# A change to a kernel

A Trainium2 kernel in Tile. Each change is traced through the code before it is run; then its result is given, and at the end why.

## The inputs

From the reference program:

~~~python
D_MODEL = 1024
BATCH = 1
SEQ = 256
DEPTH = 2
HEAD_DIM = 64
MOBA_HEADS = 8
MOBA_BLOCK = 256
MOBA_TOPK = 3
SB_HEADS = 8
MLA_HEADS = 8
MLA_Q_LORA = 256
MLA_KV_LORA = 128
MLA_NOPE = 64
MLA_ROPE = 32
MLA_V = 64
MLA_QK = MLA_NOPE + MLA_ROPE
ROPE_THETA = 500000.0
PARTIAL_ROT = HEAD_DIM // 4
Q_BLOCK = 128
D_FF = 2816
N_BRANCH = 3
BRANCH_W = 512
N_SUB = 3
EPS = 1e-6
MOBA_W = MOBA_HEADS * HEAD_DIM
SB_W = SB_HEADS * HEAD_DIM
SPLIT_1 = 3 * MOBA_W
SPLIT_2 = SPLIT_1 + 3 * SB_W
SPLIT_3 = SPLIT_2 + MLA_Q_LORA
SPLIT_4 = SPLIT_3 + MLA_KV_LORA
SPLIT_5 = SPLIT_4 + MLA_ROPE
N_IN = SPLIT_5 + N_BRANCH * D_MODEL
kernel_name = 'hybrid_moba_stickbreak_mla_macaron'
_drawn_inputs = setup_inputs
def setup_inputs(seed: int = 0) -> dict:
    key = jax.random.key(seed)
    ks = jax.random.split(key, 20)
    f32 = jnp.float32
    nrm = lambda k, shape, fan: jax.random.normal(k, shape, f32) * fan ** -0.5
    return {
        'x': jax.random.normal(ks[0], (BATCH, SEQ, D_MODEL), f32),
        'c': jax.random.normal(ks[1], (BATCH, D_MODEL), f32),
        'ada_w': 0.2 * nrm(ks[2], (DEPTH, D_MODEL, N_SUB * 3 * D_MODEL), D_MODEL),
        'ada_b': 0.01 * jax.random.normal(ks[3], (DEPTH, N_SUB * 3 * D_MODEL), f32),
        'norm_pre': 1.0 + 0.05 * jax.random.normal(ks[4], (DEPTH, N_SUB, D_MODEL), f32),
        'norm_post': 1.0 + 0.05 * jax.random.normal(ks[5], (DEPTH, N_SUB, D_MODEL), f32),
        'ffn_w_gate': nrm(ks[6], (DEPTH, 2, D_MODEL, D_FF), D_MODEL),
        'ffn_w_up': nrm(ks[7], (DEPTH, 2, D_MODEL, D_FF), D_MODEL),
        'ffn_w_down': nrm(ks[8], (DEPTH, 2, D_FF, D_MODEL), D_FF),
        'mix_w_in': nrm(ks[9], (DEPTH, D_MODEL, N_IN), D_MODEL),
        'mix_b_gate': 0.1 * jax.random.normal(ks[10], (DEPTH, N_BRANCH, D_MODEL), f32),
        'mla_q_norm': 1.0 + 0.05 * jax.random.normal(ks[11], (DEPTH, MLA_Q_LORA), f32),
        'mla_w_uq': nrm(ks[12], (DEPTH, MLA_Q_LORA, MLA_HEADS * MLA_QK), MLA_Q_LORA),
        'mla_kv_norm': 1.0 + 0.05 * jax.random.normal(ks[13], (DEPTH, MLA_KV_LORA), f32),
        'mla_w_ukv': nrm(ks[14], (DEPTH, MLA_KV_LORA, MLA_HEADS * (MLA_NOPE + MLA_V)), MLA_KV_LORA),
        'mix_w_branch': nrm(ks[15], (DEPTH, N_BRANCH, BRANCH_W, D_MODEL), BRANCH_W),
        'mix_w_out': nrm(ks[16], (DEPTH, D_MODEL, D_MODEL), D_MODEL),
    }
def setup_inputs(seed=0):
    import zlib
    import numpy as np
    out = dict(_drawn_inputs(seed))
    spreads = {}
    factors = {'mla_q_norm': 4.768}
    for name, (base, spread) in spreads.items():
        noise = np.random.default_rng([zlib.crc32(name.encode()), seed]).standard_normal(out[name].shape)
        drawn = base * np.exp(spread * noise) if base else spread * noise
        out[name] = __import__('jax').numpy.asarray(drawn.astype(out[name].dtype))
    for name, factor in factors.items():
        out[name] = (out[name] * factor).astype(out[name].dtype)
    return out
~~~

## The kernel

This version passes the check below.

~~~python
import math
from contextlib import ExitStack
import numpy as np
import concourse.bass as bass
import concourse.tile as tile
from concourse import mybir
from concourse._compat import with_exitstack
from concourse.masks import make_identity
F32 = mybir.dt.float32
F32R = mybir.dt.float32r
BF = mybir.dt.bfloat16
AF = mybir.ActivationFunctionType
OP = mybir.AluOpType
AX = mybir.AxisListType
D = 1024
S = 256
DFF = 2816
KC = D // 128
EPS = 1e-6
NEG = -1e30
@with_exitstack
def trunk(ctx, tc, x, c, vecs, ada_w, w_gate, w_up, w_down, w_in, w_uq, w_ukv, w_branch, w_out, rope, out):
    nc = tc.nc
    depth = ada_w.shape[0]
    PSUM = bass.MemoryType.PSUM
    const = ctx.enter_context(tc.tile_pool(name="const", bufs=1))
    res = ctx.enter_context(tc.tile_pool(name="res", bufs=1))
    rawp = ctx.enter_context(tc.tile_pool(name="rawp", bufs=2))
    hip = ctx.enter_context(tc.tile_pool(name="hip", bufs=6))
    lop = ctx.enter_context(tc.tile_pool(name="lop", bufs=6))
    adap = ctx.enter_context(tc.tile_pool(name="adap", bufs=2))
    small = ctx.enter_context(tc.tile_pool(name="small", bufs=2))
    psum = ctx.enter_context(tc.tile_pool(name="psum", bufs=1, space=PSUM))
    def ps(cols=S, rows=128, kind="lin"):
        t = psum.tile([128, 512], F32, name=kind, bufs={"lin": 4, "att": 3, "sum": 1}[kind])
        return t[:rows, :cols]
    ident = const.tile([128, 128], F32, name="ident")
    make_identity(nc, ident)
    identb = const.tile([128, 128], BF, name="identb")
    nc.vector.tensor_copy(identb, ident)
    onesn = {}
    for n in (D, 256, 128):
        onesn[n] = const.tile([128, 1], F32, name=f"ones{n}")
        nc.vector.memset(onesn[n], 1.0 / n)
    epst = const.tile([128, 1], F32, name="epst")
    nc.vector.memset(epst, EPS)
    scr_stack = ExitStack()
    scr = scr_stack.enter_context(tc.tile_pool(name="scr", bufs=1))
    zf = scr.tile([128, 128], F32, name="zf")
    nc.gpsimd.memset(zf, 0.0)
    mf = scr.tile([128, 128], F32, name="mf")
    nc.gpsimd.affine_select(out=mf, in_=zf, compare_op=OP.is_ge, fill=NEG, base=0,
                            pattern=[[-1, 128]], channel_multiplier=1)
    mask_qk = const.tile([128, 128], BF, name="mask_qk")
    nc.vector.tensor_copy(mask_qk, mf)
    mf2 = scr.tile([128, 128], F32, name="mf2")
    nc.gpsimd.affine_select(out=mf2, in_=zf, compare_op=OP.is_gt, fill=NEG, base=0,
                            pattern=[[1, 128]], channel_multiplier=-1)
    mask_kq = const.tile([128, 128], BF, name="mask_kq")
    nc.vector.tensor_copy(mask_kq, mf2)
    negones = const.tile([128, 128], F32, name="negones")
    nc.gpsimd.memset(negones, -1.0)
    negtri = const.tile([128, 128], F32, name="negtri")
    nc.gpsimd.affine_select(out=negtri, in_=negones, compare_op=OP.is_ge, fill=0.0, base=0,
                            pattern=[[-1, 128]], channel_multiplier=1)
    def table_after(name, *behind):
        with ExitStack() as es:
            for ins in behind:
                es.enter_context(tc.issue_after(ins.ins))
            nc.scalar.preload_act_table_set(name)
    LOG_EXP = "natural_log_exp_and_others"
    SQRT = "sqrt_and_others"
    nvec = [depth * 24, depth * 72, depth * 24, depth * 24, depth * 2, depth]
    vt = const.tile([128, sum(nvec)], F32, name="vecs")
    gpre, adab, gpost, bgate, qng, kvng = [vt[:, sum(nvec[:i]):sum(nvec[:i + 1])] for i in range(len(nvec))]
    adab = adab.rearrange("p (l n) -> p l n", l=depth)
    ropet = const.tile([128, 4, S], F32, name="ropet")
    xTt = res.tile([128, KC, S], F32, name="xT")
    xT = [xTt[:, k, :] for k in range(KC)]
    cb = const.tile([128, D], F32, name="cb")
    crow = scr.tile([1, D], F32, name="crow")
    one = scr.tile([1, 128], F32, name="one")
    nc.vector.memset(one, 1.0)
    nc.sync.dma_start(crow, c)
    for k in range(0, KC, 2):
        nc.sync.dma_start(xTt[:, k:k + 2, :], x[:, k:k + 2, :])
    nc.sync.dma_start(vt, vecs)
    for i in range(0, D, 512):
        p = ps(512)
        nc.tensor.matmul(p, one, crow[:, i:i + 512], start=True, stop=True)
        silu = nc.scalar.activation(cb[:, i:i + 512], p, AF.Silu)
    table_after(SQRT, silu)
    scr_stack.close()
    modc = const.tile([128, depth, 9, KC], F32, name="modc")
    def ada_dot(raw, l, i, k):
        nc.vector.scalar_tensor_tensor(raw, raw, 1.0, cb, op0=OP.mult, op1=OP.mult, accum_out=modc[:, l, i, k:k + 1])
    ada_todo = [(l, i, k) for l in range(depth) for i in range(9) for k in range(KC)][2 * KC:]
    ada_pos = [0]
    anchor = []
    def ada_until(l, s, part):
        n = min(24 * (3 * l + s) + int(24 * part), len(ada_todo))
        while ada_pos[0] < n:
            al, i, k = ada_todo[ada_pos[0]]
            raw = adap.tile([128, D], F32, name="ada")
            nc.sync.dma_start(raw, ada_w[al, i * D + k * 128:i * D + k * 128 + 128, :])
            with tc.issue_after(anchor[-1].ins):
                ada_dot(raw, al, i, k)
            if k == KC - 1:
                nc.vector.tensor_add(modc[:, al, i, :], modc[:, al, i, :], adab[:, al, i * KC:i * KC + KC])
            ada_pos[0] += 1
    hold = []
    def wsplit(src, kc, ncols, into=None, raws=None):
        step = max(1, min(kc, 1024 // ncols))
        src = src.rearrange("(k p) n -> p k n", p=128)
        if raws is None:
            raw = rawp.tile([128, kc, ncols], F32, name="raw")
            nc.sync.dma_start(raw, src)
            raws = [raw[:, a:min(kc, a + step), :] for a in range(0, kc, step)]
        else:
            for i, raw in enumerate(raws):
                nc.sync.dma_start(raw, src[:, i * step:(i + 1) * step, :])
        parts = []
        for a in range(0, kc, step):
            b = min(kc, a + step)
            if into is None:
                hi = hip.tile([128, b - a, ncols], F32R, name="whi")
                lo = lop.tile([128, b - a, ncols], F32R, name="wlo")
            else:
                hi, lo = [t[:, a:b, :] for t in into]
            with ExitStack() as es:
                for ins in hold:
                    es.enter_context(tc.issue_after(ins.ins))
                nc.scalar.copy(hi, raws[a // step])
                nc.vector.tensor_sub(lo, raws[a // step], hi.bitcast(F32))
            parts.append((hi, lo))
        return lambda i, k, cols=slice(None): parts[k // step][i][:, k % step, cols]
    def mm3(o, whi, wlo, ahi, alo, start, stop):
        nc.tensor.matmul(o, whi, ahi, start=start, stop=False)
        nc.tensor.matmul(o, whi, alo, start=False, stop=False)
        nc.tensor.matmul(o, wlo, ahi, start=False, stop=stop)
    def lin(o, w, wk, cols, act, ak, nk, start, stop):
        for k in range(nk):
            mm3(o, w(0, wk + k, cols), w(1, wk + k, cols), act(0, ak + k), act(1, ak + k),
                start and k == 0, stop and k == nk - 1)
    def mean_of(sqs, n, ahead=False, kind="sum"):
        t = ps(512, kind=kind)
        st = t[:, 0:2]
        for i, sq in enumerate(sqs):
            with tc.high_priority(offset=2000 if ahead and i == len(sqs) - 1 else 0):
                for h in range(2):
                    nc.tensor.matmul(st[:, h:h + 1], sq[:, h * 128:(h + 1) * 128], onesn[n],
                                     start=(i == 0 and h == 0), stop=(i == len(sqs) - 1), skip_group_check=True)
        return t
    def rstd_from(t, ahead=False):
        st = t[:, 0:2]
        with tc.high_priority(offset=2000 if ahead else 0):
            rs = small.tile([128, 2], F32, name="rs")
            ins = nc.scalar.activation(rs, st, AF.Sqrt, bias=epst)
            nc.vector.reciprocal(rs, rs)
            bc = t[:, 256:512]
            for h in range(2):
                nc.tensor.matmul(bc[:, h * 128:(h + 1) * 128], rs[:, h:h + 1].to_broadcast([128, 128]), ident,
                                 start=True, stop=True, skip_group_check=True)
        return bc, ins
    def rstd_of(sqs, n, ahead=False):
        return rstd_from(mean_of(sqs, n, ahead), ahead)
    def sum_sq(acc, src, first):
        if first:
            nc.scalar.activation(acc, src, AF.Square)
        else:
            sq = small.tile([128, S], F32, name="sq")
            nc.scalar.activation(sq, src, AF.Square)
            anchor[:] = [nc.vector.tensor_add(acc, acc, sq)]
    hTt = [res.tile([128, KC, S + 2], F32R, name=f"h{i}") for i in range(2)]
    hT = [[t[:, k, :] for k in range(KC)] for t in hTt]
    hact = lambda i, k: hT[i][k][:, :S]
    yT = res.tile([128, KC, S], F32, name="yT")
    sqp = res.tile([128, S], F32, name="sqp")
    sqx = res.tile([128, S], F32, name="sqx")
    sqm = res.tile([128, S], F32, name="sqm")
    sql = res.tile([128, S], F32, name="sql")
    def scale_col(l, s, acol, ks=slice(0, KC)):
        nc.vector.scalar_tensor_tensor(acol[:, ks], modc[:, l, 3 * s + 1, ks],
                                       1.0, gpre[:, (3 * l + s) * 8:(3 * l + s) * 8 + 8][:, ks], op0=OP.add, op1=OP.mult)
    def modulated(l, s, k, acol, rp):
        hi, lo = [t[k] for t in hT]
        t = small.tile([128, S], F32, name="pn", bufs=4)
        nc.vector.scalar_tensor_tensor(t, xT[k], acol[:, k:k + 1], rp, op0=OP.mult, op1=OP.mult)
        b = modc[:, l, 3 * s, k:k + 1]
        nc.scalar.activation(hi[:, :S], t, AF.Identity, bias=b)
        anchor[:] = [nc.vector.scalar_tensor_tensor(lo[:, :S], t, b, hi[:, :S].bitcast(F32),
                                                    op0=OP.add, op1=OP.subtract)]
    def enter(l, s, res_w, first):
        acol = small.tile([128, KC], F32, name="acol")
        scale_col(l, s, acol)
        ax, ay = small.tile([128, S], F32, name="sq"), sqx
        with tc.high_priority(offset=2000):
            nc.vector.tensor_scalar(ax, xT[0], acol[:, 0:1], None, op0=OP.mult)
            nc.vector.tensor_scalar(ay, yT[:, 0, :], acol[:, 0:1], None, op0=OP.mult)
        rs, _ = rstd_of([sqp, sqm, sql], D, True)
        bb = modc[:, l, 3 * s, :][:, :, None].to_broadcast([128, KC, 2])
        hi, lo = [t[:, :, S:S + 2] for t in hTt]
        nc.vector.tensor_copy(hi, bb)
        nc.vector.tensor_sub(lo, bb, hi.bitcast(F32))
        done = []
        for k in range(KC):
            hi, lo = hT[0][k], hT[1][k]
            with tc.high_priority(offset=2000):
                if k == 0:
                    nc.vector.tensor_mul(ay, ay, rs)
                    head = nc.vector.tensor_add(hi[:, :S], ay, ax)
                with tc.issue_after(head.ins) if k < 2 else ExitStack():
                    nc.vector.tensor_mul(yT[:, k, :], yT[:, k, :], rs)
                nc.vector.tensor_add(xT[k], xT[k], yT[:, k, :])
                if k > 0:
                    hold[:] = [nc.scalar.activation(hi[:, :S], xT[k], AF.Copy, scale=acol[:, k:k + 1])]
                last = nc.vector.scalar_tensor_tensor(lo[:, :S], xT[k], acol[:, k:k + 1], hi[:, :S].bitcast(F32),
                                               op0=OP.mult, op1=OP.subtract)
                sum_sq(sqx, xT[k], k == 0)
            order = [(t, i, j) for i, j in ((0, 0), (1, 0), (0, 1)) for t in first]
            for (p, w, cols), i, j in (order if k < KC - 1 else sorted(order, key=lambda o: first.index(o[0]))):
                done.append(nc.tensor.matmul(p, w(i, k, cols), (hi, lo)[j], start=(k == 0 and i == j == 0),
                                             stop=(k == KC - 1 and j == 1)))
        hold.append(last)
        with tc.high_priority(offset=2000):
            with tc.issue_after(done[96].ins):
                t = mean_of([sqx], D, True)
            bc, _ = rstd_from(t, True)
            rp = small.tile([128, S], F32, name="rpre", bufs=1)
            nc.scalar.copy(rp, bc)
        def finish(ks=slice(0, KC)):
            with tc.high_priority(offset=2000):
                for k in range(KC)[ks]:
                    modulated(l, s, k, acol, bc)
        return rp, finish
    def shift_col(p, scale=1.0):
        b = small.tile([128, 1], F32, name="shift", bufs=8)
        nc.vector.tensor_scalar(b, p[:, S:S + 1], scale, None, op0=OP.mult)
        return b
    def post_col(l, s, res_w):
        g = small.tile([128, KC], F32, name="gcol")
        nc.vector.scalar_tensor_tensor(g, modc[:, l, 3 * s + 2, :], 1.0,
                                       gpost[:, (3 * l + s) * 8:(3 * l + s) * 8 + 8], op0=OP.add, op1=OP.mult)
        if res_w != 1.0:
            nc.vector.tensor_scalar(g, g, res_w, None, op0=OP.mult)
        return g
    def out_tile(n, p, g):
        if n < KC - 1:
            if n < KC - 2:
                sum_sq(sqp, p, n == 0)
            else:
                nc.scalar.activation(sqm, p, AF.Square)
            nc.scalar.activation(yT[:, n, :], p, AF.Copy, scale=g[:, n:n + 1])
        else:
            nc.scalar.activation(sql, p, AF.Square)
            nc.vector.tensor_scalar(yT[:, n, :], p, g[:, n:n + 1], None, op0=OP.mult)
    NF = DFF // 128
    def ffn(l, f, s, res_w, opening=None, ahead=None):
        with ExitStack() as es:
            midp = es.enter_context(tc.tile_pool(name="mid", bufs=1))
            ftmp = es.enter_context(tc.tile_pool(name="ftmp", bufs=2))
            if opening is None:
                wdp = es.enter_context(tc.tile_pool(name="wdp", bufs=1))
            mid = [[midp.tile([128, S], F32R, name=f"mid{i}_{n}") for n in range(NF)] for i in range(2)]
            sg = {}
            last_silu = [None]
            def evac(src, n, p, r=None):
                if src == 0:
                    sg[n] = ftmp.tile([128, S], F32, name="sg", bufs=4) if r is None else yT[:, n, :]
                    if r is None:
                        last_silu[0] = nc.scalar.activation(sg[n], p[:, :S], AF.Silu)
                    else:
                        with tc.high_priority(offset=2000 if n < 3 else 0):
                            nc.vector.tensor_mul(sg[n], p[:, :S], r)
                            b = shift_col(p)
                        nc.scalar.activation(sg[n], sg[n], AF.Silu, bias=b)
                else:
                    m = ftmp.tile([128, S], F32, name="m")
                    if r is None:
                        nc.vector.tensor_mul(m, p[:, :S], sg[n])
                    else:
                        nc.vector.tensor_mul(m, p[:, :S], r)
                        nc.vector.scalar_tensor_tensor(m, m, shift_col(p), sg[n], op0=OP.add, op1=OP.mult)
                    nc.scalar.copy(mid[0][n], m)
                    anchor[:] = [nc.vector.tensor_sub(mid[1][n], m, mid[0][n].bitcast(F32))]
            W = (w_gate[l, f], w_up[l, f])
            ws = {(0, 0): ahead} if ahead else {}
            def weights(src, n):
                g, j = divmod(n - n0, 2)
                if (src, g) not in ws:
                    c0 = (n0 + 2 * g) * 128
                    ws[src, g] = wsplit(W[src][:, c0:min(c0 + 256, DFF)], KC, min(256, DFF - c0))
                return ws[src, g], slice(j * 128, j * 128 + 128)
            n0 = NO if opening else 0
            todo = [(src, n) for g in range(n0, NF, 2) for src in (0, 1) for n in range(g, min(g + 2, NF))]
            if opening is None:
                todo = ([(0, n) for n in range(6)] + [(1, n) for n in range(6)] + todo[12:])
                first = [(ps(S + 2, kind="lin" if i < 4 else "att"),) + weights(*t) for i, t in enumerate(todo[:6])]
                rp, finish = enter(l, s, res_w, first)
                evac(*todo[0], first[0][0], rp)
                finish()
                for i in range(1, 6):
                    evac(*todo[i], first[i][0], rp)
                todo = todo[6:]
            else:
                opening(W, evac)
            for i, (src, n) in enumerate(todo):
                ada_until(l, s, 0.9 * i / len(todo))
                p = ps()
                w, cols = weights(src, n)
                lin(p, w, 0, cols, hact, 0, KC, True, True)
                evac(src, n, p)
            table_after(SQRT, last_silu[0])
            mact = lambda i, k: mid[i][k]
            gc = post_col(l, s, 0.5)
            if opening is not None:
                wdp = es.enter_context(tc.tile_pool(name="wdp", bufs=1))
            for g in range(D // 256):
                pp = [ps(), ps()]
                for k0 in range(0, NF, 8):
                    kc = min(8, NF - k0)
                    w = wsplit(w_down[l, f][k0 * 128:(k0 + kc) * 128, g * 256:(g + 1) * 256], kc, 256,
                               [wdp.tile([128, kc, 256], F32R, name=f"wd{k0}_{i}") for i in range(2)] if g == 3 and k0 else None)
                    for j in range(2):
                        lin(pp[j], w, 0, slice(j * 128, (j + 1) * 128), mact, k0, kc, k0 == 0, k0 + kc == NF)
                for j in range(2):
                    out_tile(2 * g + j, pp[j], gc)
                ada_until(l, s, 1)
    def mixer(l, s, res_w):
        with ExitStack() as es:
            mp = es.enter_context(tc.tile_pool(name="mix", bufs=1))
            at = es.enter_context(tc.tile_pool(name="att", bufs=2))
            R = slice(64, 96)
            swap16 = [(i ^ 16) for i in range(32)]
            swap8 = [(i ^ 8) if i < 16 else i for i in range(32)]
            def win(c0, ncols):
                return wsplit(w_in[l][:, c0:c0 + ncols], KC, ncols)
            def rope_parts(xa, sh, shape, part, tab, mask):
                nc.vector.stream_shuffle(sh, xa, mask)
                C = ropet[part, tab, :]
                Sn = ropet[part, tab + 1, :]
                if len(shape) == 3:
                    C = C[:, None, :].to_broadcast(shape)
                    Sn = Sn[:, None, :].to_broadcast(shape)
                nc.vector.tensor_mul(sh, sh, Sn)
                nc.vector.tensor_mul(xa, xa, C)
            def rope_apply(xa, sh, shape, part, tab, mask):
                rope_parts(xa, sh, shape, part, tab, mask)
                nc.vector.tensor_add(xa, xa, sh)
            def sub_norm(src, nk, gcol, name):
                sq = small.tile([128, S], F32, name="sqs")
                for k in range(nk):
                    sum_sq(sq, src[:, k, :], k == 0)
                t = mean_of([sq], nk * 128, kind="att")
                yield
                rs, ins = rstd_from(t)
                hi = mp.tile([128, nk, S], F32R, name=name + "hi")
                lo = mp.tile([128, nk, S], F32R, name=name + "lo")
                for k in range(nk):
                    nc.vector.scalar_tensor_tensor(src[:, k, :], src[:, k, :], gcol[:, k:k + 1], rs,
                                                   op0=OP.mult, op1=OP.mult)
                    nc.scalar.copy(hi[:, k, :], src[:, k, :])
                    nc.vector.tensor_sub(lo[:, k, :], src[:, k, :], hi[:, k, :].bitcast(F32))
                yield (lambda i, k: (hi, lo)[i][:, k, :]), ins
            cols = [slice(0, 128), slice(128, 256)]
            def chunk_pieces(dst, c0, scale, done=0):
                ws = {}
                def piece(n):
                    if n // 2 not in ws:
                        ws[n // 2] = win(c0 + (n // 2) * 256, 256)
                    p = ps()
                    lin(p, ws[n // 2], 0, cols[n % 2], hact, 0, KC, True, True)
                    nc.scalar.activation(dst[:, n, :], p, AF.Copy, scale=scale)
                return [(2.6, lambda n=n: piece(n)) for n in range(done, 4)]
            def token_pieces(dst, c0):
                ws = {}
                def piece(g, t):
                    if g not in ws:
                        ws[g] = win(c0 + g * 256, 256)
                    w = ws[g]
                    p = ps()
                    ts = cols[t]
                    for k in range(KC):
                        mm3(p, hT[0][k][:, ts], hT[1][k][:, ts], w(0, k), w(1, k), k == 0, k == KC - 1)
                    nc.scalar.copy(dst[:, t, g * 256:(g + 1) * 256], p)
                return [(2.6, lambda g=g, t=t: piece(g, t)) for g in range(2) for t in range(2)]
            def gate_pieces(n, name, box):
                ws = {}
                def piece(m):
                    if m == 0:
                        box["g"] = mp.tile([128, 8, S], F32, name=name)
                    if m // 2 not in ws:
                        ws[m // 2] = win(3488 + n * D + (m // 2) * 256, 256)
                    p = ps()
                    lin(p, ws[m // 2], 0, cols[m % 2], hact, 0, KC, True, True)
                    b = 24 * l + 8 * n + m
                    nc.scalar.activation(box["g"][:, m, :], p, AF.Identity, bias=bgate[:, b:b + 1])
                    if m == KC - 1:
                        box["sig"] = nc.scalar.activation(box["g"], box["g"], AF.Sigmoid)
                        if n != 2:
                            table_after(LOG_EXP, box["sig"])
                return [(2.6, lambda m=m: piece(m)) for m in range(KC)]
            def branch_pieces(n, y, box, done=None):
                ws = {}
                def piece(m):
                    if m // 4 not in ws:
                        ws[m // 4] = wsplit(w_branch[l, n][:, (m // 4) * 512:(m // 4) * 512 + 512], 4, 512)
                    p = ps()
                    lin(p, ws[m // 4], 0, slice((m % 4) * 128, (m % 4) * 128 + 128), y["act"], 0, 4, True, True)
                    nc.vector.tensor_mul(box["g"][:, m, :], p, box["g"][:, m, :])
                    if done is not None:
                        done(m)
                return [(1.3, lambda m=m: piece(m)) for m in range(KC)]
            def weighted(y, po, wT, v, h):
                hd = slice(h * 64, h * 64 + 64)
                nc.tensor.matmul(y[po:po + 64, :], v[:, 0, hd], wT[:, 0:S], start=True, stop=False,
                                 skip_group_check=True)
                nc.tensor.matmul(y[po:po + 64, 128:S], v[:, 1, hd], wT[:, S:S + 128], start=False, stop=True,
                                 skip_group_check=True)
            def softmax_head(q, k):
                sc = ps(384, kind="att")
                nc.tensor.matmul(sc[:, 0:128], q[:, 0:128], k[:, 0:128], start=True, stop=False)
                nc.tensor.matmul(sc[:, 0:128], identb, mask_qk, start=False, stop=True)
                nc.tensor.matmul(sc[:, 128:384], q[:, 128:256], k[:, 0:256], start=True, stop=False,
                                 skip_group_check=True)
                nc.tensor.matmul(sc[:, 256:384], identb, mask_qk, start=False, stop=True, skip_group_check=True)
                nm = at.tile([128, 2], F32, name="nm", bufs=3)
                sm = at.tile([128, 2], F32, name="sm", bufs=3)
                P = at.tile([128, 384], F32, name="P", bufs=3)
                for t, cs in ((0, slice(0, 128)), (1, slice(128, 384))):
                    nc.vector.reduce_max(nm[:, t:t + 1], sc[:, cs], axis=AX.X, negate=True)
                    last_exp[0] = nc.scalar.activation(P[:, cs], sc[:, cs], AF.Exp, bias=nm[:, t:t + 1],
                                                       accum_out=sm[:, t:t + 1])
                r = at.tile([128, 2], F32, name="r", bufs=3)
                nc.vector.reciprocal(r, sm)
                for t, cs in ((0, slice(0, 128)), (1, slice(128, 384))):
                    anchor[:] = [nc.vector.tensor_scalar(P[:, cs], P[:, cs], r[:, t:t + 1], None, op0=OP.mult)]
                yield
                pt = ps(384, kind="att")
                for i in range(3):
                    nc.tensor.transpose(pt[:, i * 128:(i + 1) * 128], P[:, i * 128:(i + 1) * 128], ident)
                wT = at.tile([128, 384], F32, name="wT")
                nc.scalar.copy(wT, pt)
                yield wT
            def stick_head(q, k):
                z = ps(384, kind="att")
                nc.tensor.matmul(z[:, 0:256], k[:, 0:128], q[:, 0:256], start=True, stop=False,
                                 skip_group_check=True)
                nc.tensor.matmul(z[:, 256:384], k[:, 128:256], q[:, 128:256], start=False, stop=False,
                                 skip_group_check=True)
                nc.tensor.matmul(z[:, 0:128], identb, mask_kq, start=False, stop=False, skip_group_check=True)
                nc.tensor.matmul(z[:, 256:384], identb, mask_kq, start=False, stop=False, skip_group_check=True)
                e = at.tile([128, 384], F32, name="P", bufs=3)
                nc.scalar.activation(e, z, AF.Abs)
                nc.scalar.activation(e, e, AF.Exp, scale=-1.0)
                nc.scalar.activation(e, e, AF.Ln, bias=1.0)
                anchor[:] = [nc.vector.scalar_tensor_tensor(e, z, 0.0, e, op0=OP.max, op1=OP.add)]
                yield
                nc.tensor.matmul(z[:, 0:256], negtri, e[:, 0:256], start=False, stop=False, skip_group_check=True)
                nc.tensor.matmul(z[:, 128:256], negones, e[:, 256:384], start=False, stop=False,
                                 skip_group_check=True)
                nc.tensor.matmul(z[:, 256:384], negtri, e[:, 256:384], start=False, stop=True,
                                 skip_group_check=True)
                wT = at.tile([128, 384], F32, name="wT")
                nc.scalar.activation(wT, z, AF.Exp)
                yield wT
            last_exp = [None]
            def attend(fn, q, k, v, box, fill, lag):
                hi = mp.tile([128, 4, S], F32R, name="ybhi", bufs=2)
                lo = mp.tile([128, 4, S], F32R, name="yblo", bufs=2)
                box["act"] = lambda i, k: (hi, lo)[i][:, k, :]
                gens, wts, ys = {}, {}, {}
                NS = 9 + lag
                done, spent, total = 0, 0.0, sum(w for w, _ in fill)
                for t in range(NS):
                    h = t - lag - 1
                    if h >= 0:
                        if h % 2 == 0:
                            ys[h // 2] = ps(S, kind="sum")
                        y = ys[h // 2]
                        weighted(y, 64 * (h % 2), wts.pop(h), v, h)
                        if h % 2:
                            nc.scalar.copy(hi[:, h // 2, :], y)
                            nc.vector.tensor_sub(lo[:, h // 2, :], y, hi[:, h // 2, :].bitcast(F32))
                    if 0 <= t - lag < 8:
                        wts[t - lag] = next(gens.pop(t - lag))
                    if t < 8:
                        gens[t] = fn(q(t), k(t))
                        next(gens[t])
                    while done < len(fill) and (spent < total * (t + 1) / NS or t == NS - 1):
                        spent += fill[done][0]
                        fill[done][1]()
                        done += 1
                        progress()
            steps = [0]
            def progress():
                steps[0] += 1
                if steps[0] % 2 == 0:
                    ada_until(l, s, min(1.0, max(0, steps[0] - 14) / 54))
            wb = [win(1536 + 256 * i, 256) for i in range(3)]
            first = [(ps(S + 2, kind="lin" if i < 4 else "att"), wb[i // 2], cols[i % 2]) for i in range(6)]
            rp, finish = enter(l, s, res_w, first)
            qkb = mp.tile([128, 8, S], F32, name="km")
            vb = mp.tile([128, 2, 512], F32, name="vm")
            qka = mp.tile([128, 8, S], F32, name="qk")
            va = mp.tile([128, 2, 512], F32, name="v")
            def evac_first(i):
                p, dst, scale = first[i][0], qkb[:, i, :], 0.125 if i < 4 else 1.0
                with tc.high_priority(offset=2000 if i < 2 else 0):
                    nc.vector.tensor_mul(dst, p[:, :S], rp)
                    nc.scalar.activation(dst, dst, AF.Identity, bias=shift_col(p, scale), scale=scale)
            evac_first(0)
            finish(slice(0, 4))
            evac_first(1)
            finish(slice(4, 8))
            for i in range(2, 6):
                evac_first(i)
            for _, piece in chunk_pieces(qkb[:, 4:8], 2048, 1.0, 2):
                piece()
            cq, ckv, kr = yT[:, 0:2, :], yT[:, 2:3, :], yT[:, 3, :]
            wq, wk = win(3072, 256), win(3328, 160)
            for w, cs, dst in ((wq, cols[0], cq[:, 0, :]), (wq, cols[1], cq[:, 1, :]), (wk, cols[0], ckv[:, 0, :]),
                               (wk, slice(64, 160), kr[:96])):
                p = ps(S, dst.shape[0])
                lin(p, w, 0, cs, hact, 0, KC, True, True)
                nc.scalar.copy(dst, p)
            norms = []
            for i, (_, piece) in enumerate(token_pieces(vb, 2560)):
                piece()
                if i == 1:
                    norms = [sub_norm(cq, 2, qng[:, 2 * l:2 * l + 2], "cqn"),
                             sub_norm(ckv, 1, kvng[:, l:l + 1], "ckn")]
                    for n in norms:
                        next(n)
            (cqn, i0), (ckn, i1) = [next(n) for n in norms]
            table_after(LOG_EXP, i0, i1)
            krs = mp.tile([128, 4, S], F32, name="sh")[R, 0, :]
            rope_apply(kr[R], krs, [32, S], R, 2, swap16)
            krot = mp.tile([128, S], F32, name="krot")
            nc.vector.tensor_copy(krot[R], kr[R])
            def rope_half(qk, a):
                sh = mp.tile([128, 4, S], F32, name="sh")
                rope_apply(qk[:, 4 * a:4 * a + 4, :], sh, [128, 4, S], slice(0, 128), 0, swap8)
            qm, km, vm = yT, qkb, vb
            def up_pieces():
                ws = {}
                def w_of(name):
                    if name not in ws:
                        ws[name] = wsplit(w_uq[l], 2, 768) if name == "q" else wsplit(w_ukv[l], 1, 1024)
                    return ws[name]
                def q_up(h):
                    p = ps()
                    lin(p, w_of("q"), 0, slice(64 * h, 64 * h + 128), cqn, 0, 2, True, True)
                    for j in range(2):
                        nc.scalar.activation(qm[:64, h + j, :], p[64 * j:64 * j + 64], AF.Copy, scale=96 ** -0.5)
                def q_rot(a):
                    p = ps()
                    lin(p, w_of("q"), 0, slice(512 + 128 * a, 640 + 128 * a), cqn, 0, 2, True, True)
                    nc.scalar.activation(rot[:, a, :], p, AF.Copy, scale=96 ** -0.5)
                    if a == 1:
                        sh = mp.tile([128, 4, S], F32, name="sh")[:, 0:2, :]
                        rope_parts(rot, sh, [128, 2, S], slice(0, 128), 2, swap16)
                        for j in range(4):
                            part = slice(32 * j, 32 * j + 32)
                            nc.vector.tensor_add(qm[R].rearrange("p (a j) s -> p a j s", j=4)[:, :, j, :],
                                                 rot[part], sh[part])
                def k_up(h):
                    if h == 0:
                        nc.vector.tensor_copy(km[R], krot[R][:, None, :].to_broadcast([32, 8, S]))
                    p = ps()
                    lin(p, w_of("k"), 0, slice(64 * h, 64 * h + 128), ckn, 0, 1, True, True)
                    for j in range(2):
                        nc.scalar.copy(km[:64, h + j, :], p[64 * j:64 * j + 64])
                def v_up(t):
                    w = w_of("k")
                    vv = [w(i, 0, slice(512, 1024)) for i in range(2)]
                    p = ps(512)
                    mm3(p, ckn(0, 0)[:, cols[t]], ckn(1, 0)[:, cols[t]], vv[0], vv[1], True, True)
                    nc.scalar.copy(vm[:, t, :], p)
                rot = mp.tile([128, 2, S], F32, name="rot")
                return ([(0.65, lambda a=a: q_rot(a)) for a in range(2)]
                        + [(0.65, lambda h=h: q_up(h)) for h in range(0, 8, 2)]
                        + [(0.33, lambda h=h: k_up(h)) for h in range(0, 8, 2)]
                        + [(0.65, lambda t=t: v_up(t)) for t in range(2)])
            def of64(qk, c0):
                return lambda h: qk[64 * (h % 2):64 * (h % 2) + 64, c0 + h // 2, :]
            ga, gb, gc = {}, {}, {}
            yc, ya, yb = {}, {}, {}
            qa_p = chunk_pieces(qka[:, 0:4], 0, 0.125)
            ka_p = chunk_pieces(qka[:, 4:8], 512, 1.0)
            ropes = [(0, lambda a=a: rope_half(qka, a)) for a in range(2)]
            attend(stick_head, of64(qkb, 0), of64(qkb, 4), vb, yb,
                   qa_p + ka_p + ropes[:1] + token_pieces(va, 1024) + ropes[1:], 1)
            def add_a(m):
                nc.vector.tensor_add(gb["g"][:, m, :], gb["g"][:, m, :], ga["g"][:, m, :])
            attend(softmax_head, of64(qka, 0), of64(qka, 4), va, ya,
                   up_pieces() + gate_pieces(1, "ga", gb) + branch_pieces(1, yb, gb), 2)
            attend(softmax_head, lambda h: qm[:96, h, :], lambda h: km[:96, h, :], vm, yc,
                   gate_pieces(0, "gb", ga) + branch_pieces(0, ya, ga, add_a) + gate_pieces(2, "gb", gc), 2)
            table_after(SQRT, last_exp[0], gc["sig"])
            def add_c(m):
                g = gc["g"][:, m, :]
                nc.vector.tensor_add(g, g, gb["g"][:, m, :])
                nc.scalar.copy(hT[0][m][:, :S], g)
                nc.vector.tensor_sub(hT[1][m][:, :S], g, hT[0][m][:, :S].bitcast(F32))
            for _, piece in branch_pieces(2, yc, gc, add_c):
                piece()
            ada_until(l, s, 1)
            gcol = post_col(l, s, 1.0)
            for g in range(4):
                if g == 2:
                    ahead = wsplit(w_gate[l, 1][:, :256], KC, 256, raws=[mp.tile([128, 4, 256], F32, name=n) for n in ("v", "vm")])
                w = wsplit(w_out[l][:, g * 256:(g + 1) * 256], KC, 256,
                           [mp.tile([128, KC, 256], F32R, name=n) for n in (("ga", "gb"), ("km", "qk"))[g - 2]]
                           if g > 1 else None)
                pp = [ps(), ps()]
                for k0, nk in ((0, KC - 1), (KC - 1, 1)) if g == 0 else ((0, KC),):
                    for j in range(2):
                        lin(pp[j], w, k0, cols[j], hact, k0, nk, k0 == 0, k0 + nk == KC)
                for j in range(2):
                    out_tile(2 * g + j, pp[j], gcol)
                ada_until(l, s, 1)
        return ahead
    NO = 6
    def open_ada(k, pool):
        raw = pool.tile([128, 2, D], F32, name="oada", bufs=3)
        nc.sync.dma_start(raw, ada_w[0].rearrange("(i k p) n -> p k i n", p=128, k=KC)[:, k, 0:2, :])
        for i in range(2):
            ada_dot(raw[:, i, :], 0, i, k)
        nc.vector.tensor_add(modc[:, 0, 0:2, k], modc[:, 0, 0:2, k],
                             adab[:, 0].rearrange("p (i k) -> p i k", k=KC)[:, 0:2, k])
    def opening(W, evac):
        with tc.tile_pool(name="open", bufs=2) as op:
            with tc.high_priority(offset=2000):
                for k in range(0, KC, 2):
                    sq = yT[:, k:k + 2, :]
                    if k < 4:
                        nc.vector.tensor_mul(sq, xTt[:, k:k + 2, :], xTt[:, k:k + 2, :])
                    else:
                        nc.scalar.activation(sq, xTt[:, k:k + 2, :], AF.Square)
                    if k > 0:
                        nc.vector.tensor_add(yT[:, 0:2, :], yT[:, 0:2, :], sq)
                nc.vector.tensor_add(yT[:, 0, :], yT[:, 0, :], yT[:, 1, :])
                bc, _ = rstd_of([yT[:, 0, :]], D)
                rp = small.tile([128, S], F32, name="rpre", bufs=1)
                nc.scalar.copy(rp, bc)
            acol = small.tile([128, KC], F32, name="acol")
            banks = [ps(512, kind="lin" if j < 4 else "att") for j in range(NO)]
            def load(k):
                raw = rawp.tile([128, 2, NO * 128], F32, name="raw")
                for a in range(2):
                    nc.sync.dma_start(raw[:, a, :], W[a][k * 128:(k + 1) * 128, :NO * 128])
                parts = []
                for a in range(2):
                    hi = hip.tile([128, NO * 128], F32R, name="whi")
                    lo = lop.tile([128, NO * 128], F32R, name="wlo")
                    nc.scalar.copy(hi, raw[:, a, :])
                    nc.vector.tensor_sub(lo, raw[:, a, :], hi.bitcast(F32))
                    parts.append((hi, lo))
                return parts
            open_ada(0, op)
            parts = load(0)
            for k in range(KC):
                if k + 1 < KC:
                    ahead = load(k + 1)
                    open_ada(k + 1, op)
                with tc.high_priority(offset=2000 if k == 0 else 0):
                    scale_col(0, 0, acol, slice(k, k + 1))
                    modulated(0, 0, k, acol, rp)
                for j in range(NO):
                    for a in range(2):
                        o = banks[j][:, a * 256:(a + 1) * 256]
                        whi, wlo = [t[:, j * 128:(j + 1) * 128] for t in parts[a]]
                        last = k == KC - 1 and a == 1
                        for i, (wt, act) in enumerate(((whi, 0), (whi, 1), (wlo, 0))):
                            nc.tensor.matmul(o, wt, hact(act, k), start=(k == 0 and a == 0 and i == 0),
                                             stop=(last and i == 2), skip_group_check=True)
                parts = ahead
        nc.sync.dma_start(ropet, rope.rearrange("r p s -> p r s"))
        for j in range(NO):
            evac(0, j, banks[j][:, :256])
            evac(1, j, banks[j][:, 256:])
    for l in range(depth):
        ffn(l, 0, 0, 0.5, opening if l == 0 else None)
        ahead = mixer(l, 1, 0.5)
        ffn(l, 1, 2, 1.0, ahead=ahead)
    rs, _ = rstd_of([sqp, sqm, sql], D)
    for k in range(0, KC, 2):
        for j in range(k, k + 2):
            nc.vector.tensor_mul(yT[:, j, :], yT[:, j, :], rs)
            nc.vector.tensor_add(xT[j], xT[j], yT[:, j, :])
        nc.sync.dma_start(out[:, k:k + 2, :], xTt[:, k:k + 2, :])
def _rope_tables():
    def table(n_rot):
        inv = np.power(np.float32(500000.0), -np.arange(0, n_rot, 2, dtype=np.float32) / np.float32(n_rot))
        ang = np.arange(S, dtype=np.float32)[:, None] * inv[None, :].astype(np.float32)
        return np.cos(ang).T.astype(np.float32), np.sin(ang).T.astype(np.float32)
    r = np.zeros((4, 128, S), np.float32)
    r[0] = 1.0
    c, s = table(16)
    for h in (0, 64):
        r[0, h:h + 8] = c
        r[0, h + 8:h + 16] = c
        r[1, h:h + 8] = -s
        r[1, h + 8:h + 16] = s
    c, s = table(32)
    for h in range(0, 128, 32):
        r[2, h:h + 16] = c
        r[2, h + 16:h + 32] = c
        r[3, h:h + 16] = -s
        r[3, h + 16:h + 32] = s
    return r
def _layout(inp):
    def columns(a):
        return np.asarray(a).reshape(-1, 128)
    depth = inp['ada_w'].shape[0]
    x = np.asarray(inp['x']).reshape(S, KC, 128).transpose(2, 1, 0)
    vecs = np.concatenate([columns(inp[n]) for n in ('norm_pre', 'ada_b', 'norm_post', 'mix_b_gate',
                                                     'mla_q_norm', 'mla_kv_norm')]).T
    uq = np.asarray(inp['mla_w_uq']).reshape(depth, 256, 8, 96)
    ukv = np.asarray(inp['mla_w_ukv']).reshape(depth, 128, 8, 128)
    def parts(w):
        return np.concatenate([w[..., :64].reshape(depth, w.shape[1], -1), w[..., 64:].reshape(depth, w.shape[1], -1)],
                              axis=2)
    arrays = {'x': x, 'c': inp['c'], 'vecs': vecs, 'ada_w': np.asarray(inp['ada_w']).transpose(0, 2, 1)}
    for n in ('ffn_w_gate', 'ffn_w_up', 'ffn_w_down', 'mix_w_in'):
        arrays[n] = inp[n]
    arrays['mla_w_uq'], arrays['mla_w_ukv'] = parts(uq), parts(ukv)
    for n in ('mix_w_branch', 'mix_w_out'):
        arrays[n] = inp[n]
    arrays['rope'] = _rope_tables()
    return {n: np.ascontiguousarray(a) for n, a in arrays.items()}
def kernel(**inputs):
    import concourse.bacc as _bacc
    from concourse.bass_utils import run_bass_kernel_spmd as _run
    nc = _bacc.Bacc("TRN2", target_bir_lowering=False, num_devices=1)
    arrays, args = {}, []
    for name, a in _layout(inputs).items():
        arrays[f"in_{name}_dram"] = a
        args.append(nc.dram_tensor(f"in_{name}_dram", a.shape, mybir.dt.from_np(a.dtype), kind="ExternalInput").ap())
    args.append(nc.dram_tensor("out_0_dram", (128, KC, S), F32, kind="ExternalOutput").ap())
    with tile.TileContext(nc) as tc:
        trunk(tc, *args)
    r = _run(nc, [arrays], core_ids=[0])
    return np.ascontiguousarray(r.results[0]["out_0_dram"].transpose(2, 1, 0)).reshape(1, S, D)
~~~

## The check

Each version is built for the chip and then run in the instruction-level simulator with its race detector on. The run must end, and the outputs must be finite and agree with the reference within bounds. A version can fail by a data race, a semaphore race, a deadlock, NaN or inf, wrong values, a read of memory that it has not written, or a refusal by the build. The simulator fills memory that was never written with NaN and refuses most reads of bytes that still belong to an earlier tile. Tile gives a tile its slot at its first write; tiles of one tag take their slots in the order in which the code first writes them, while other ready work may be reordered; a deadlock over slots is found when the kernel is built. The race detector takes semaphore waits and drains, with what follows from them, as order. Queue order serves between TensorE's matmuls and transposes, except in the row-tile case below; on another engine it does not order a compute instruction's write after an earlier compute instruction's read, whatever the distance. It also counts as data races, when nothing orders them, two engines on one PSUM bank and 32-partition quadrant, reads included; two matmuls from different row tiles of one tiling mode into one bank and quadrant; and two Pool instructions in which different Q7 cores both read or both write the same 16 partitions, the cores being counted from each operand's start partition. A wait on an engine's compute instruction covers its earlier compute instructions. Most reads of SBUF or PSUM bytes last written under another tensor's name are refused, padding included.

## Change 1, to the kernel above

~~~diff
--- before.py
+++ after.py
@@ -93,7 +93,7 @@
     scr_stack.close()
     modc = const.tile([128, depth, 9, KC], F32, name="modc")
     def ada_dot(raw, l, i, k):
-        nc.vector.scalar_tensor_tensor(raw, raw, 1.0, cb, op0=OP.mult, op1=OP.mult, accum_out=modc[:, l, i, k:k + 1])
+        return nc.vector.scalar_tensor_tensor(raw, raw, 1.0, cb, op0=OP.mult, op1=OP.mult, accum_out=modc[:, l, i, k:k + 1])
     ada_todo = [(l, i, k) for l in range(depth) for i in range(9) for k in range(KC)][2 * KC:]
     ada_pos = [0]
     anchor = []
@@ -180,7 +180,7 @@
     sqm = res.tile([128, S], F32, name="sqm")
     sql = res.tile([128, S], F32, name="sql")
     def scale_col(l, s, acol, ks=slice(0, KC)):
-        nc.vector.scalar_tensor_tensor(acol[:, ks], modc[:, l, 3 * s + 1, ks],
+        return nc.vector.scalar_tensor_tensor(acol[:, ks], modc[:, l, 3 * s + 1, ks],
                                        1.0, gpre[:, (3 * l + s) * 8:(3 * l + s) * 8 + 8][:, ks], op0=OP.add, op1=OP.mult)
     def modulated(l, s, k, acol, rp):
         hi, lo = [t[k] for t in hT]
@@ -621,14 +621,7 @@
                     out_tile(2 * g + j, pp[j], gcol)
                 ada_until(l, s, 1)
         return ahead
-    NO = 6
-    def open_ada(k, pool):
-        raw = pool.tile([128, 2, D], F32, name="oada", bufs=3)
-        nc.sync.dma_start(raw, ada_w[0].rearrange("(i k p) n -> p k i n", p=128, k=KC)[:, k, 0:2, :])
-        for i in range(2):
-            ada_dot(raw[:, i, :], 0, i, k)
-        nc.vector.tensor_add(modc[:, 0, 0:2, k], modc[:, 0, 0:2, k],
-                             adab[:, 0].rearrange("p (i k) -> p i k", k=KC)[:, 0:2, k])
+    NO = 7
     def opening(W, evac):
         with tc.tile_pool(name="open", bufs=2) as op:
             with tc.high_priority(offset=2000):
@@ -646,36 +639,62 @@
                 nc.scalar.copy(rp, bc)
             acol = small.tile([128, KC], F32, name="acol")
             banks = [ps(512, kind="lin" if j < 4 else "att") for j in range(NO)]
+            bias = adab[:, 0].rearrange("p (i k) -> p i k", k=KC)
             def load(k):
+                rows = slice(k * 128, (k + 1) * 128)
+                ada = [None, None]
+                for i in (1, 0):
+                    ada[i] = op.tile([128, D], F32, name=f"oada{i}", bufs=3)
+                    nc.sync.dma_start(ada[i], ada_w[0, i * D + k * 128:i * D + k * 128 + 128, :])
                 raw = rawp.tile([128, 2, NO * 128], F32, name="raw")
                 for a in range(2):
-                    nc.sync.dma_start(raw[:, a, :], W[a][k * 128:(k + 1) * 128, :NO * 128])
-                parts = []
-                for a in range(2):
-                    hi = hip.tile([128, NO * 128], F32R, name="whi")
-                    lo = lop.tile([128, NO * 128], F32R, name="wlo")
-                    nc.scalar.copy(hi, raw[:, a, :])
-                    nc.vector.tensor_sub(lo, raw[:, a, :], hi.bitcast(F32))
-                    parts.append((hi, lo))
-                return parts
-            open_ada(0, op)
-            parts = load(0)
+                    nc.sync.dma_start(raw[:, a, :], W[a][rows, :NO * 128])
+                return ada, raw
+            chain = []
+            def queue(fn, *args, **kw):
+                with tc.issue_after(chain[-1].ins) if chain else ExitStack():
+                    chain.append(fn(*args, **kw))
+            def split(raw, a):
+                hi = hip.tile([128, NO * 128], F32R, name="whi")
+                lo = lop.tile([128, NO * 128], F32R, name="wlo")
+                nc.scalar.copy(hi, raw[:, a, :])
+                queue(nc.vector.tensor_sub, lo, raw[:, a, :], hi.bitcast(F32))
+                return hi, lo
+            def low_part(k):
+                queue(nc.vector.scalar_tensor_tensor, hT[1][k][:, :S], pn[k], modc[:, 0, 0, k:k + 1],
+                      hT[0][k][:, :S].bitcast(F32), op0=OP.add, op1=OP.subtract)
+            loaded = [load(k) for k in range(2)]
+            pn = []
             for k in range(KC):
-                if k + 1 < KC:
-                    ahead = load(k + 1)
-                    open_ada(k + 1, op)
-                with tc.high_priority(offset=2000 if k == 0 else 0):
-                    scale_col(0, 0, acol, slice(k, k + 1))
-                    modulated(0, 0, k, acol, rp)
-                for j in range(NO):
-                    for a in range(2):
-                        o = banks[j][:, a * 256:(a + 1) * 256]
-                        whi, wlo = [t[:, j * 128:(j + 1) * 128] for t in parts[a]]
-                        last = k == KC - 1 and a == 1
-                        for i, (wt, act) in enumerate(((whi, 0), (whi, 1), (wlo, 0))):
-                            nc.tensor.matmul(o, wt, hact(act, k), start=(k == 0 and a == 0 and i == 0),
-                                             stop=(last and i == 2), skip_group_check=True)
-                parts = ahead
+                if 0 < k < KC - 1:
+                    loaded.append(load(k + 1))
+                ada, raw = loaded[k]
+                for i in (1, 0):
+                    queue(ada_dot, ada[i], 0, i, k)
+                if k > 0:
+                    low_part(k - 1)
+                queue(nc.vector.tensor_add, modc[:, 0, 0:2, k], modc[:, 0, 0:2, k], bias[:, 0:2, k])
+                if k > 0:
+                    parts = [split(raw, 0)]
+                queue(scale_col, 0, 0, acol, slice(k, k + 1))
+                if k > 0:
+                    parts.append(split(raw, 1))
+                pn.append(small.tile([128, S], F32, name="pn", bufs=4))
+                queue(nc.vector.scalar_tensor_tensor, pn[k], xT[k], acol[:, k:k + 1], rp, op0=OP.mult, op1=OP.mult)
+                hi, lo = [t[k][:, :S] for t in hT]
+                nc.scalar.activation(hi, pn[k], AF.Identity, bias=modc[:, 0, 0, k:k + 1])
+                if k == 0:
+                    parts = [split(raw, a) for a in range(2)]
+                if k == KC - 1:
+                    low_part(k)
+                ops = [(i, j, a) for i in range(3) for j in range(NO) for a in range(2)]
+                if k == KC - 1:
+                    ops.sort(key=lambda o: o[1:])
+                for i, j, a in ops:
+                    nc.tensor.matmul(banks[j][:, a * 256:(a + 1) * 256], parts[a][i == 1][:, j * 128:(j + 1) * 128],
+                                     (hi, hi, lo)[i], start=(k == 0 and a == 0 and i == 0),
+                                     stop=(k == KC - 1 and a == 1 and i == 2), skip_group_check=True)
+            anchor[:] = chain[-1:]
         nc.sync.dma_start(ropet, rope.rearrange("r p s -> p r s"))
         for j in range(NO):
             evac(0, j, banks[j][:, :256])
~~~

### Trace

1. The hunks in order.
 - `ada_dot` now returns its instruction. No operand alters.
 - `scale_col` now returns its instruction. No operand alters.
 - `NO` goes from 6 to 7 and `open_ada` is removed. This touches the PSUM tags `lin`/`att`, the widths of `raw`, `whi` and `wlo`, and `n0` in `ffn`.
 - `load(k)` now issues only DMAs, into two tags `oada0`/`oada1` with bufs=3 in pool `open`, and into `raw` with bufs=2.
 - `queue`, `split` and `low_part` are new, and put VectorE work in one `issue_after` chain.
 - The k loop is rewritten: `modulated` is inlined, its low half becomes `low_part`, and the matmuls run i outermost.
 - `anchor[:] = chain[-1:]` is new.

2. PSUM banks. `banks = [ps(512, kind="lin" if j < 4 else "att") for j in range(NO)]` takes four `lin` and three `att` with NO = 7. `ps` gives `lin` 4, `att` 3 and `sum` 1, which makes 8 banks. `rstd_of` before the loop uses `sum`. All seven accumulators fit, and each has its own bank.

3. Does the odd `n0 = 7` break the remaining gate and up columns? `range(7, 22, 2)` gives g = 7, 9, ..., 21. The last pair holds n = 21 alone: `divmod(14, 2)` is (7, 0), c0 = 21*128 = 2688, and `min(256, 2816 - 2688)` is 128. `wsplit` then has step = min(8, 1024//128) = 8, one part of [128, 8, 128], which is 4 KiB, the existing size of `whi`. The slice is 0:128. Closed.

4. Slot sizes. `raw` in the opening is 2*896*4 = 7168 bytes against 8192 for [128, 8, 256]. `whi` is 896*4 = 3584 bytes against 4096. The `oada` tags take 2*3*4096 = 24576 bytes, and the old single tag took 3*8192 = 24576. Nothing grows.

5. Slots of `raw`. `loaded = [load(k) for k in range(2)]` fills both. At k = 1, `loaded.append(load(2))` needs the slot of raw 0, whose readers, `split(raw, a)` in trip 0, are already in the code. At k = 6, load(7) takes the slot of raw 5, read in trip 5. The `oada` tags at trip k need the slot of k - 2, whose `ada_dot` came in trip k - 2. No cycle arises.

6. `whi`/`wlo` have six slots and two tiles per trip, so trip k reuses those of trip k - 3, whose matmuls precede. `pn` has four slots: trip 4 reuses pn[0], whose last reader, `low_part(0)`, is coded in trip 1. Closed.

7. Can the chain make a VectorE instruction wait for a later one? Trip 0 runs `ada_dot` for i = 1, then i = 0, the `tensor_add`, `scale_col`, the multiply into pn[0], then two `tensor_sub`. The multiply needs `rp`, which comes from instructions before the loop that are outside the chain. Each `tensor_sub` needs a ScalarE copy of a DMA'd `raw`. Trip 1 adds two `ada_dot`, then `low_part(0)`, which needs pn[0], modc[0,0,0] and hT[0][0], all written in trip 0. No instruction needs a later link through these inputs. The write by `low_part` has another relation, taken up in step 9.

8. modc. `ada_dot(ada[i], 0, i, k)` writes column k of rows 0 and 1, and the `tensor_add` adds `bias[:, 0:2, k]` before `scale_col` reads row 1 and the activation reads row 0. `low_part(k-1)` sits between, and reads column k - 1, already biased. The `ada_w` rows match those `ada_until` uses, and `ada_todo` still skips the first 16. Closed.

9. Who writes the low half that the matmuls read? In trip k the code has `hi, lo = [t[k][:, :S] for t in hT]`, then for `ops` the moving operand `(hi, hi, lo)[i]`. At i = 2 that is `lo`, that is hT[1][k], with weight `parts[a][False]`, the high weight. The only writer in the opening is `low_part(k)`, output `hT[1][k][:, :S]`. Its calls are `if k > 0: low_part(k - 1)` and `if k == KC - 1: low_part(k)`.
 - Trip 0: neither condition holds. The 14 matmuls with i = 2 name hT[1][0]. `low_part(0)` is coded only in trip 1.
 - Trip 3: `low_part(2)` is called, while the matmuls read hT[1][3].
 - Trip 7: `low_part(6)`, then `low_part(7)` before the matmuls, which read hT[1][7]. Only this trip is right.

10. Could an earlier write cover those bytes? `hTt` is made by `res.tile([128, KC, S + 2], F32R, name=f"h{i}")`, without a fill. Its other writers are `modulated`, `enter`, and `add_c` in the mixer, all coded after the opening of layer 0. The old loop called `modulated(0, 0, k, acol, rp)` in the same trip before the matmuls; that call is gone. So at trip 0 nothing has written any byte of h1.

11. Could scheduling put `low_part(0)` ahead of the matmuls? Tile derives dependencies from the order in which the code names accesses. The matmuls read hT[1][0] first and `low_part(0)` writes it later, so the relation is write-after-read: the write follows the read. Reordering of ready work cannot turn that around. No manual edge goes the other way: `queue` adds edges only among VectorE instructions. The first i = 2 matmul therefore reads h1 before its first write, when h1 has not even been given a slot. Followed to a failure: a read of memory never written, on every schedule.

12. The remaining accumulation. `start` is true at k = 0, a = 0, i = 0 for each j. With i outermost and a innermost, that is the first matmul in each bank. The Trainium skill's page "PSUM — Partial Sum Buffer" states that the first matmul with the flag clears the bits of the whole 2 KiB bank, and that later ones overwrite where the bit is clear, so the a = 1 half is begun correctly. In trip 7 the sort by (j, a) is stable, i stays ascending, and stop falls on a = 1, i = 2. Closed.

13. After the loop, `anchor[:] = chain[-1:]` holds a VectorE instruction, and `evac(1, j, ...)` replaces it before `ada_until` runs. `evac` alternates src 0 and 1, so four `sg` slots suffice for seven columns. Closed.

14. Weighing. Banks, slots, chain order and space all hold. The one fault is the low activation half: trips 0 to 6 multiply by hT[1][k] one trip before its writer is coded, and nothing earlier fills it. It is certain on any schedule, and is met at the first i = 2 matmul of trip 0. The most direct face of it is a read of memory never written. The forecast is a failure by that read.

Verdict before the run: it reads memory that it has not written, or goes out of bounds (chance of passing: 3 in 100).

### Result

The version read memory that it had not written, or went out of bounds.

~~~text
RuntimeError: Attempt to read data for sbuf tensor h1_138 (id: 27) accessed memory that's uninitialized
~~~

## Trying a fix

Steps 9 to 11 found this fault. The message's `h1_138` is the `res` tile named `h1`, the low half `hT[1]`, read by the i = 2 matmuls of trip 0 before `low_part(0)`, coded in trip 1. The repair writes each trip's low half before that trip's matmuls.

~~~diff
--- before.py
+++ after.py
@@ -672,6 +672,4 @@
                 for i in (1, 0):
                     queue(ada_dot, ada[i], 0, i, k)
-                if k > 0:
-                    low_part(k - 1)
                 queue(nc.vector.tensor_add, modc[:, 0, 0:2, k], modc[:, 0, 0:2, k], bias[:, 0:2, k])
                 if k > 0:
@@ -686,6 +684,5 @@
                 if k == 0:
                     parts = [split(raw, a) for a in range(2)]
-                if k == KC - 1:
-                    low_part(k)
+                low_part(k)
                 ops = [(i, j, a) for i in range(3) for j in range(NO) for a in range(2)]
                 if k == KC - 1:
~~~

Every trip now writes `hT[1][k][:, :S]` from `pn[k]`, the biased shift and the high half before the matmuls name it, so all eight chunks are covered once. The chain still runs forward: `low_part(k)` needs only links and a ScalarE activation coded earlier. `pn` keeps four slots and space is unchanged. The remaining risk is a fault in the seven-column opening that the read hid, such as in the later columns starting at 7; the trace closed those. Chance of passing: 90 in 100.

The patched version passed the check.

The pass confirms that the read was the fault; the patched version was not run on a chip. The patch cures the fault. It gives up the one-trip delay of `low_part`: in trips 0 to 6 it now stands in the chain ahead of the next trip's `ada_dot`. Moving the i = 2 matmuls of trip k - 1 behind `low_part(k - 1)` would be another place to mend. Neither hunk was tested alone.

## Why change 1 failed

The rule comes from the check's own terms: a version can fail by a read of memory that it has not written. Tile derives dependencies from the order in which the code names accesses, so a write coded after a read follows it. In the kernel before the change, the call `modulated(0, 0, k, acol, rp)` wrote both halves before the same trip's matmuls.

A chip would be harmed as well (not run): by the code, trips 0 to 6 would multiply the high weights by whatever bytes `h1` held, in place of the low half.

The trace in hindsight. The forecast was right. Step 9 decided it by running trips 0, 3 and 7 against the calls of `low_part`; steps 10 and 11 closed off an earlier writer and a favourable reordering. Recounted, the 14 matmuls are 7 columns times 2 halves, the `oada` tags total 24576 bytes as before, and the banks total 8.

Step 11 says `h1` "has not even been given a slot"; that rests on the first-write rule, and the message does not confirm it. The result settles the doubt left in step 14: the read of unwritten memory was reported, rather than NaN in an output or a build stop. The patched version passed, so no second fault lay behind it that the check could find.

To carry over. When a loop is software-pipelined so that one operand's write moves to the next trip, check in trip 0 that every read of that operand moved with it, and in the last trip that the leftover write precedes its reads.
